# A change to a kernel

A Trainium2 kernel in Tile for eight cores. Each change is traced through the code before it is run; then its result is given, and at the end why.

## The inputs

From the reference program:

~~~python
D_MODEL = 1024
BATCH = 1
SEQ = 1024
DEPTH = 2
MEM_LEN = 256
N_BRANCH = 4
BRANCH_W = 512
BLOCK_Q = 128
A_GROUPS = 4
A_CHUNK = 128
A_GW = BRANCH_W // A_GROUPS
B_HEADS = 8
B_KV = 2
B_GQ = B_HEADS // B_KV
B_HD = 64
CMP_LEN = 32
CMP_STRIDE = 16
SEL_LEN = 64
SEL_N = 8
WIN = 256
C_HEADS = 8
C_HD = 64
M_HEADS = 4
M_HD = BRANCH_W // M_HEADS
ROPE_THETA = 10000.0
EPS = 1e-6
NEG = -1e30
BIG = 1e9
IN_SIZES = (
    BRANCH_W, BRANCH_W, BRANCH_W,
    B_HEADS * B_HD, B_KV * B_HD, B_KV * B_HD, B_KV * B_HD,
    B_KV * B_HD, B_KV * B_HD, B_KV * B_HD, B_HEADS * 3, BRANCH_W,
    C_HEADS * C_HD, C_HEADS * C_HD, C_HEADS * C_HD, C_HEADS, BRANCH_W,
    M_HEADS * M_HD, BRANCH_W,
)
D_IN = int(sum(IN_SIZES))
IN_SPLITS = tuple(int(c) for c in np.cumsum(IN_SIZES)[:-1])
kernel_name = 'hybrid_gmlp_nsa_fox_mem_block'
_drawn_inputs = setup_float32
def setup_float32(seed: int = 0) -> dict:
    key = jax.random.key(0)
    k = jax.random.split(key, 21)
    f32 = jnp.float32
    nrm = lambda kk, shape, sc: jax.random.normal(kk, shape, f32) * sc
    L, D = DEPTH, D_MODEL
    return {
        'x': nrm(k[0], (BATCH, SEQ, D), 1.0),
        'mem': nrm(k[1], (BATCH, MEM_LEN, D), 1.0),
        'w_in': nrm(k[2], (L, D, D_IN), D ** -0.5),
        'g_pre': 1.0 + nrm(k[3], (L, D), 0.02),
        'g_post': 1.0 + nrm(k[4], (L, D), 0.02),
        'g_mem': 1.0 + nrm(k[5], (L, D), 0.02),
        'w_mem_kv': nrm(k[6], (L, D, 2 * BRANCH_W), D ** -0.5),
        'a_ln_g': 1.0 + nrm(k[7], (L, BRANCH_W), 0.02),
        'a_ln_b': nrm(k[8], (L, BRANCH_W), 0.02),
        'a_ws': nrm(k[9], (L, A_GROUPS, A_CHUNK, A_CHUNK), A_CHUNK ** -0.5),
        'a_bs': 1.0 + nrm(k[10], (L, A_GROUPS, A_CHUNK), 0.1),
        'b_cmp_pos_k': nrm(k[11], (L, CMP_LEN, B_HD), 0.02),
        'b_cmp_w1_k': nrm(k[12], (L, CMP_LEN * B_HD, B_HD), (CMP_LEN * B_HD) ** -0.5),
        'b_cmp_w2_k': nrm(k[13], (L, B_HD, B_HD), B_HD ** -0.5),
        'b_cmp_pos_v': nrm(k[14], (L, CMP_LEN, B_HD), 0.02),
        'b_cmp_w1_v': nrm(k[15], (L, CMP_LEN * B_HD, B_HD), (CMP_LEN * B_HD) ** -0.5),
        'b_cmp_w2_v': nrm(k[16], (L, B_HD, B_HD), B_HD ** -0.5),
        'c_fbias': 2.0 + nrm(k[17], (L, C_HEADS), 0.5),
        'w_br': nrm(k[18], (L, N_BRANCH, BRANCH_W, D), BRANCH_W ** -0.5),
        'w_gate': nrm(k[19], (L, D, N_BRANCH, D), D ** -0.5),
        'w_o': nrm(k[20], (L, D, D), D ** -0.5),
    }
def setup_float32(seed=0):
    import zlib
    import numpy as np
    out = dict(_drawn_inputs(seed))
    spreads = {}
    factors = {'g_mem': 8.0,
     'a_ln_g': 30.481,
     'a_ln_b': 32.847,
     'b_cmp_pos_k': 64.0,
     'b_cmp_pos_v': 42.43,
     'a_bs': 4.124,
     'b_cmp_w1_k': 6.227,
     'b_cmp_w2_k': 6.236,
     'c_fbias': 3.513}
    for name, (base, spread) in spreads.items():
        noise = np.random.default_rng([zlib.crc32(name.encode()), seed]).standard_normal(out[name].shape)
        drawn = base * np.exp(spread * noise) if base else spread * noise
        out[name] = jnp.asarray(drawn.astype(out[name].dtype))
    for name, factor in factors.items():
        out[name] = (out[name] * factor).astype(out[name].dtype)
    return out
def setup_inputs():
    return {k: jnp.asarray(v).astype(jnp.bfloat16) for k, v in setup_float32(0).items()}
~~~

## The kernel

This version passes the check below. Parts that the changes do not touch are left out, as marked.

~~~python
import numpy as np
import ml_dtypes
from concourse import mybir
import concourse.bass as bass
BF = mybir.dt.bfloat16
F32 = mybir.dt.float32
I32 = mybir.dt.int32
AF = mybir.ActivationFunctionType
ALU = mybir.AluOpType
AX = mybir.AxisListType
NEG = -1e30
BIG = 1e9
EPS = 1e-6
GROUP = [list(range(8))]
CORES = ("core_a", "core_b", "hbm")
A_U, B_Q, B_KC, B_VC, B_KS, B_VS, B_KW, B_VW, B_G, B_Z = 0, 1536, 2048, 2176, 2304, 2432, 2560, 2688, 2816, 2840
C_Q, C_K, C_V, C_F, C_Z, M_Q = 3352, 3864, 4376, 4888, 4896, 5408
def input_shard_spec():
    return {
        "x": (None, CORES, None),
        "w_mem_kv": (None, None, CORES),
        "w_br": (None, None, None, CORES),
        "w_gate": (None, None, None, CORES),
    }
def _consts():
# ... lines 26 to 29 left out
    for m in range(128):
        if m % 64 < 32:
            rot[m + 32, m] = -1.0
        else:
            rot[m - 32, m] = 1.0
    mask_qk = np.where(f > p, NEG, 0.0)
# ... lines 36 to 52 left out
        rrow[r * 128:(r + 1) * 128, 96 + (r // 4) * 4:100 + (r // 4) * 4] = 1.0
    sel = np.zeros((2, 128, 64), np.float32)
    for g in range(2):
        sel[g, g * 64:(g + 1) * 64] = np.eye(64)
    s = np.arange(1024)[None, :]
    ind = (s // 64 == np.arange(16)[:, None]).astype(np.float32)
    esel = ind
    t = 512 + np.arange(4)[None, :, None] * 128 + np.arange(128)[:, None, None]
    cur = t // 64
    blk = np.arange(16)[None, None, :]
    forced = (blk == 0) | (blk == cur) | (blk == cur - 1)
    future = blk > cur
    ia = np.where(forced | future, 0.0, 1.0).reshape(128, 64)
    ib = np.where(forced, BIG, np.where(future, NEG, 0.0)).reshape(128, 64)
    cf = np.concatenate([tri01, np.ones((128, 128)), ia, ib], 1).astype(np.float32)
    g4 = (np.arange(512)[None, :] // 128 == np.arange(4)[:, None]).astype(np.float32)
    bf = ml_dtypes.bfloat16
    return cb1.astype(bf), cb2.astype(bf), esel.astype(bf), cf, g4.astype(bf), rrow, sel.astype(bf)
def weave(*gens):
    gens = list(gens)
    while gens:
        for g in list(gens):
            try:
                next(g)
            except StopIteration:
                gens.remove(g)
def take(g, n):
    for _ in range(n):
        next(g, None)
class K:
    T2 = {"junk", "h", "mp", "mpT", "fy", "nyw", "nys", "cmp", "cmp0", "cmp1", "mg", "mgt0", "mgt1", "mgt2", "mgt3", "ybT", "ycT", "nacc", "cpT", "cpn", "ya", "ym", "azs", "mzs", "vl", "mkvmine", "mq", "wsT", "kvr", "rx", "rc", "rs", "impm", "kt1", "kvs", "ga", "gq", "ge0", "ge1", "po0", "po1", "junkf", "P", "wPr", "sPa", "fPa", "sw", "sz", "fw"}
    SAME = {"yamA": "wm", "wo1": "wa2", "gt": "wa1", "wPT": "kvA", "memw": "kvA", "sPb": "ybA", "fPb": "ycA", "mgA": "hT", "wkv": "kvA", "xa0": "ycA", "xa1": "ybA"}
    gate_on = None
    def __init__(self, tc, ins, outs, P, PS):
        self.tc, self.nc, self.ins, self.out, self.P, self.PS = tc, tc.nc, ins, outs[0], P, PS
    def sb(self, shape, dt, name, bufs=1):
        tag = self.SAME.get(name, name)
        if name in self.T2:
            tag, bufs = "t2", 13
        return self.P.tile(list(shape), dt, name=name, tag=tag, bufs=bufs)
    def mm(self, dt=F32):
        n = 512 if dt == F32 else 1024
        return self.PS.tile([128, n], dt, name="mm", tag="mm", bufs=2)
    def big(self):
        return self.PS.tile([128, 1024], F32, name="big", tag="big", bufs=2)
    def small(self, dt=F32):
        n = 512 if dt == F32 else 1024
        return self.PS.tile([128, n], dt, name="small", tag="small", bufs=2)
    def mark(self):
        return len(self.nc.cur_bb.bb.instructions)
    def span(self, a, b=None, eng=None):
        return [i for i in list(self.nc.cur_bb.bb.instructions)[a:b] if eng is None or i.engine == eng]
    def hold(self, insts, behind, sync=False):
        info = mybir.DependencyInfo(mybir.DependencyClass.NoSync, mybir.DependencyReason.DATA)
        for i in insts:
            if i.engine == behind.engine and i.name != behind.name:
                self.tc.add_manual_dep(i, behind.name, info, reason="order")
    def ttr(self, out, a, b, op):
        self.nc.vector.tensor_tensor(out, a, b, op=op)
    def rsqrt16(self, v, n, name):
        nc = self.nc
        a = self.sb([128, n], F32, name + "a", 2)
        t = self.sb([128, n], F32, name + "t", 2)
# ... lines 116 to 123 left out
    def allgather(self, dst, src):
        with self.tc.collective(replica_groups=GROUP, shared_outs=[dst], sems=1) as cc:
            cc.remote_dma_broadcast_einops(dst, src, remote_sem=cc.sems[0], repeat="R p f -> S p R f")
            cc.wait_inc(cc.sems[0], 16, acquire=[dst])
    def alltoall(self, dst, src):
        with self.tc.collective(replica_groups=GROUP, shared_outs=[dst], sems=1) as cc:
            cc.remote_dma_broadcast_einops(dst, src, remote_sem=cc.sems[0], rearrange="R p S f -> S p R f")
            cc.wait_inc(cc.sems[0], 16, acquire=[dst])
    def load(self, out, in_):
        i = self.nc.sync.dma_start(out=out, in_=in_)
        if self.gate_on is not None:
            self.tc.add_manual_dep(i.ins, self.gate_on, mybir.DependencyInfo(mybir.DependencyClass.Sync, mybir.DependencyReason.DATA), reason="load behind exchange")
        return i
    def setup(self):
        nc, ins = self.nc, self.ins
# ... lines 139 to 169 left out
        E = mybir.EngineType
        self.engines = E.PE, E.DVE, E.Activation
        self.consts = cb2, e2, cf, g4, sel
    def heat(self, n, behind=None):
        ps = self.mm()
        for j in range(n):
            i = self.nc.tensor.matmul(ps[:], lhsT=self.blank[:, 0:128], rhs=self.blank[:], start=True, stop=True).ins
            if behind is not None:
                self.hold([i], behind)
    def consts_q(self):
        c2 = self.sb([128, 1024], BF, "c2")
        self.load(c2[:], self.nc.inline_tensor(self.consts[0], name="kc2")[:, :])
        self.cos, self.sin = c2[:, 0:512], c2[:, 512:1024]
    def consts_k(self):
        nc = self.nc
        cb2, e2, cfn, g4n, seln = self.consts
        self.sel = self.sb([128, 64], BF, "sel")
        self.Kb = self.sb([128, 1024], BF, "Kb")
        self.Kw = self.sb([128, 1024], BF, "Kw")
        self.load(self.sel[:], nc.inline_tensor(seln.reshape(256, 64), name="ksel")[bass.ds(self.grp * 128, 128), :])
        self.load(self.Kb[64:80, :], nc.inline_tensor(e2, name="ke2")[:, :])
        self.Qb = self.sb([128, 1024], BF, "Qb")
        self.Qw = self.sb([128, 1024], BF, "Qw")
        self.Qc = self.sb([128, 1024], BF, "Qc")
        self.Kc = self.sb([128, 1024], BF, "Kc")
        self.V = self.sb([128, 8, 3, 64], BF, "V")
        self.Kd = self.sb([128, 1040], BF, "Kd")
        nc.gpsimd.memset(self.Kd[:, 1024:1040], 0.0)
    def consts_rest(self):
        nc = self.nc
        cb2, e2, cfn, g4n, seln = self.consts
        cf = self.sb([128, 384], F32, "cf")
        self.g4 = self.sb([4, 512], BF, "g4")
        self.load(cf[:], nc.inline_tensor(cfn, name="kcf")[:, :])
        self.load(self.g4[:], nc.inline_tensor(g4n, name="kg4")[:, :])
        self.tri, self.ones = cf[:, 0:128], cf[:, 128:256]
        self.ia, self.ib = cf[:, 256:320], cf[:, 320:384]
    def load_kv(self, l):
        W = self.ins["w_in"][l].rearrange("(p t) n -> p t n", t=8)
        self.wkv = self.sb([128, 8, 768], BF, "wkv")
        self.load(self.wkv[:], W[:, :, B_KC:B_KC + 768])
    def load_a(self, l):
        ins = self.ins
        W = ins["w_in"][l].rearrange("(p t) n -> p t n", t=8)
        self.ws = self.sb([128, 4, 128], BF, "ws")
        self.load(self.ws[:], ins["a_ws"][l].rearrange("g t s -> t g s"))
        self.bs = self.sb([4, 128], BF, "bs")
        self.load(self.bs[:], ins["a_bs"][l])
        self.ln = self.sb([128, 2, 512], BF, "ln")
        self.load(self.ln[:, 0, :], ins["a_ln_g"][l].partition_broadcast(128))
        self.load(self.ln[:, 1, :], ins["a_ln_b"][l].partition_broadcast(128))
        self.wa = [None] * 3
        for j in (1, 0, 2):
            self.wa[j] = self.sb([128, 8, 512], BF, "wa%d" % j)
            self.load(self.wa[j][:], W[:, :, j * 512:(j + 1) * 512])
    def load_m(self, l):
        W = self.ins["w_in"][l].rearrange("(p t) n -> p t n", t=8)
        self.wm = self.sb([128, 8, 1024], BF, "wm")
        for c in (0, 512):
            self.load(self.wm[:, :, c:c + 512], W[:, :, M_Q + c:M_Q + c + 512])
    def cols(self, l, dst, off, n=64):
        W = self.ins["w_in"][l].rearrange("(p t) n -> p t n", t=8)
        self.load(dst, W[:, :, bass.ds(off, n)])
    def load_q(self, l):
        self.wt = self.sb([128, 8, 192], BF, "wt")
        self.cols(l, self.wt[:, :, 128:192], B_Q + self.pid * 64)
    def load_cmp(self, l, j):
        ins = self.ins
        if j == 0:
            self.w1 = self.sb([128, 32, 64], BF, "w1")
            self.w2 = self.sb([64, 2, 64], BF, "w2")
            self.pos = self.sb([32, 128], BF, "pos")
        n = "kv"[j]
        self.load(self.w1[j * 64:(j + 1) * 64], ins["b_cmp_w1_" + n][l].rearrange("(l d) e -> d l e", l=32))
        self.load(self.w2[:, j], ins["b_cmp_w2_" + n][l])
        self.load(self.pos[:, j * 64:j * 64 + 64], ins["b_cmp_pos_" + n][l])
    def load_rows(self, l):
        pid = self.pid
        wr = self.wr = self.sb([128, 8, 196], BF, "wr")
        self.cols(l, wr[:, :, 0:64], C_V + pid * 64)
        self.cols(l, wr[:, :, 64:128], C_Z + pid * 64)
        self.cols(l, wr[:, :, 128:192], B_Z + pid * 64)
        self.cols(l, wr[:, :, 192:195], B_G + pid * 3, 3)
        self.cols(l, wr[:, :, 195:196], C_F + pid, 1)
        self.cols(l, self.wt[:, :, 0:64], C_Q + pid * 64)
        self.cols(l, self.wt[:, :, 64:128], C_K + pid * 64)
        self.fb = self.sb([128, 1], BF, "fb")
        self.load(self.fb[:], self.ins["c_fbias"][l:l + 1, bass.ds(pid, 1)].partition_broadcast(128))
    def load_g(self, l):
        ins = self.ins
        self.wg = self.sb([128, 8, 4, 128], BF, "wg")[:]
        self.load(self.wg, ins["w_gate"][l].rearrange("(p t) n e -> p t n e", t=8))
    def load_up(self, l):
        ins = self.ins
        self.wam = self.sb([128, 2, 4, 128], BF, "wam")
        for j, n in enumerate((0, 3)):
            self.load(self.wam[:, j], ins["w_br"][l, n].rearrange("(p t) e -> p t e", t=4))
        self.wbc = self.sb([128, 2, 8, 128], BF, "wbc")
        for j, n in enumerate((1, 2)):
            for h in range(2):
                self.load(self.wbc[h * 64:(h + 1) * 64, j], ins["w_br"][l, n].rearrange("(r p) e -> p r e", p=64))
        self.gp = self.sb([128, 1024], BF, "gp")
        self.load(self.gp[:], ins["g_post"][l].partition_broadcast(128))
    def load_mem(self):
        nc, ins = self.nc, self.ins
        memw = self.sb([128, 3, 2048], BF, "memw")
        mem = self.mem = memw[:, 0].rearrange("p (j d) -> p j d", j=2)
        self.load(mem, ins["mem"][0].rearrange("(j p) d -> p j d", p=128))
        wk = self.wk = memw[:, 1].rearrange("p (l t e) -> p l t e", l=2, t=8)
        self.mT = memw[:, 2].rearrange("p (t m) -> p t m", t=8)
        gm = self.sb([128, 2, 8], BF, "gm")
        for l in range(2):
            self.load(wk[:, l], ins["w_mem_kv"][l].rearrange("(p t) e -> p t e", t=8))
            self.load(gm[:, l], ins["g_mem"][l].rearrange("(p t) -> p t", t=8))
        for l in range(2):
            nc.gpsimd.tensor_tensor(wk[:, l], wk[:, l], gm[:, l].unsqueeze(2).broadcast_to([128, 8, 128]), op=ALU.mult)
    def mem_kv(self):
        nc, mem, wk = self.nc, self.mem, self.wk
        ss = self.sb([128, 2], F32, "mss")
        junk = self.sb([128, 1024], BF, "junk")
        for j in range(2):
            nc.scalar.activation(junk[:], mem[:, j, :], AF.Square, accum_out=ss[:, j:j + 1])
        nc.vector.tensor_scalar(ss[:], ss[:], 1.0 / 1024, EPS, op0=ALU.mult, op1=ALU.add)
        r = self.rsqrt16(ss[:], 2, "mr")
        for j in range(2):
            nc.vector.tensor_scalar(mem[:, j, :], mem[:, j, :], r[:, j:j + 1], 1.0 / 16, op0=ALU.mult, op1=ALU.mult)
        mT = self.mT
        yield
        for j in range(2):
            pt = self.mm(BF)
            for t in range(8):
                nc.tensor.transpose(pt[:, t * 128:(t + 1) * 128], mem[:, j].rearrange("p (d t) -> p t d", t=8)[:, t, :], self.ident)
            nc.scalar.copy(mT[:, :, j * 128:(j + 1) * 128], pt[:].rearrange("p (t m) -> p t m", t=8))
            yield
        mine = self.sb([128, 2, 256], BF, "mkvmine")
        ps = self.mm()
        for l in range(2):
            for t in range(8):
                nc.tensor.matmul(ps[:, l * 256:(l + 1) * 256], lhsT=wk[:, l, t], rhs=mT[:, t, :], start=t == 0, stop=t == 7)
        nc.scalar.copy(mine[:].rearrange("p l m -> p (l m)"), ps[:])
        self.mkv = self.sb([128, 8, 512], BF, "mkv")
        self.allgather(self.mkv[:], mine[:].rearrange("p l m -> p (l m)"))
        yield
    def load_o(self, l):
        self.wo = []
        for hf in range(2):
            wo = self.sb([128, 8, 512], BF, "wo%d" % hf)
            self.load(wo[:], self.ins["w_o"][l].rearrange("(r p) n -> p r n", p=128)[:, :, hf * 512:(hf + 1) * 512])
            self.wo.append(wo)
    def mem_v(self):
        nc = self.nc
        self.mv = []
        for l in range(2):
            mv = self.sb([128, 2, 4, 128], BF, "mv%d" % l)
            pt = self.mm(BF)
            for mb in range(2):
                for h in range(4):
                    o = (mb * 4 + h) * 128
                    nc.tensor.transpose(pt[:, o:o + 128], self.mkv[:, 4 + h, l * 256 + mb * 128: l * 256 + mb * 128 + 128], self.ident)
            nc.scalar.copy(mv[:].rearrange("p a b c -> p (a b c)"), pt[:])
            self.mv.append(mv)
    def pre(self, l):
        nc, ins = self.nc, self.ins
        gpre = self.gpre[l]
        src = self.x
        if l == 0:
            src = self.xb
            self.sxx = self.sb([128, 1], F32, "sxx")
            junk = self.sb([128, 1024], BF, "junk")
            nc.scalar.activation(junk[:], src[:], AF.Square, accum_out=self.sxx[:])
            self.rx = self.rsqrt(self.sxx, 1.0 / 1024, 1, "rx0")
        h = self.sb([128, 1024], BF, "h")
        nc.vector.tensor_scalar(h[:, 0:512], src[:, 0:512], self.rx[:], None, op0=ALU.mult)
        nc.scalar.activation(h[:, 512:1024], src[:, 512:1024], AF.Copy, scale=self.rx[:])
        if l == 0:
            self.heat(13)
        pts = [self.small(BF), self.small(BF)]
        for t in (4, 0, 5, 1, 6, 2, 7, 3):
            i = nc.tensor.transpose(pts[t // 4][:, (t % 4) * 128:(t % 4 + 1) * 128], h[:].rearrange("p (d t) -> p t d", t=8)[:, t, :], self.ident)
        self.heat(6, i.ins)
        self.hT = self.sb([128, 8, 128], BF, "hT")
        for t in range(5, 8):
            nc.scalar.activation(self.hT[:, t], pts[1][:, (t - 4) * 128:(t - 3) * 128], AF.Copy, scale=gpre[:, t:t + 1])
        self.sent = nc.vector.tensor_tensor(self.hT[:, 0:4], pts[0][:, 0:512].rearrange("p (t m) -> p t m", t=4), gpre[:, 0:4].unsqueeze(2).broadcast_to([128, 4, 128]), op=ALU.mult)
        nc.vector.tensor_scalar(self.hT[:, 4], pts[1][:, 0:128], gpre[:, 4:5], None, op0=ALU.mult)
        self.hA = self.sb([128, 8, 8, 128], BF, "hA")
        self.allgather(self.hA[:].rearrange("p r t m -> p r (t m)"), self.hT[:].rearrange("p t m -> p (t m)"))
    def warm(self, func, n=24):
        w = self.sb([128, 1], F32, "warm")
        m = self.mark()
        i = self.nc.scalar.activation(w[:], self.eps[:, 0:1], func).ins
        for b in [j for j in self.span(0, m, i.engine) if j.bass_priority is not None][-n:]:
            self.hold([i], b)
    def rsqrt(self, v, scale, eps, name):
        nc = self.nc
# ... lines 365 to 368 left out
    def branch_a(self, l):
        nc = self.nc
        gel = [None, None]
        for j in (1, 0):
            gel[j] = self.sb([128, 512], F32, "ge%d" % j)
            pu = self.mm()
            for t in range(8):
                nc.tensor.matmul(pu[:], lhsT=self.hT[:, t], rhs=self.wa[j][:, t, :], start=t == 0, stop=t == 7)
            nc.scalar.activation(gel[j][:], pu[:], AF.Gelu_apprx_tanh)
            if j == 0:
# ... lines 379 to 381 left out
        for t in range(8):
            nc.tensor.matmul(pz[:], lhsT=self.hT[:, t], rhs=self.wa[2][:, t, :], start=t == 0, stop=t == 7)
        zs = self.sb([128, 512], BF, "azs")
        nc.scalar.activation(zs[:], pz[:], AF.Tanh, scale=0.5)
        nc.vector.scalar_tensor_tensor(zs[:], zs[:], 1.0, pz[:], op0=ALU.add, op1=ALU.mult)
        wsT = self.sb([128, 4, 128], BF, "wsT")
        pt = self.mm(BF)
# ... lines 389 to 411 left out
        yield
        self.yam = self.sb([128, 8, 128], BF, "yam")
        pt = self.mm(BF)
        for t in range(4):
            nc.tensor.transpose(pt[:, t * 128:(t + 1) * 128], y[:].rearrange("p (d t) -> p t d", t=4)[:, t, :], self.ident)
        nc.scalar.copy(self.yam[:, 0:4].rearrange("p t m -> p (t m)"), pt[:, 0:512])
    def branch_m(self, l):
        nc = self.nc
        pq = self.mm()
        for h in range(4):
            for t in range(8):
                nc.tensor.matmul(pq[:, h * 128:(h + 1) * 128], lhsT=self.wm[:, t, h * 128:(h + 1) * 128], rhs=self.hT[:, t], start=t == 0, stop=t == 7)
        q = self.sb([128, 4, 128], BF, "mq")
        nc.scalar.activation(q[:].rearrange("p h m -> p (h m)"), pq[:], AF.Copy, scale=128 ** -0.5)
        pz = self.mm()
        for t in range(8):
            nc.tensor.matmul(pz[:], lhsT=self.hT[:, t], rhs=self.wm[:, t, 512:1024], start=t == 0, stop=t == 7)
        zs = self.sb([128, 512], BF, "mzs")
        nc.scalar.activation(zs[:], pz[:], AF.Tanh, scale=0.5)
# ... lines 431 to 433 left out
        den = self.sb([128, 4], F32, "mden")
        p = self.sb([128, 4, 256], BF, "mp")
        for a in range(2):
            S = self.mm()
            for h in (2 * a, 2 * a + 1):
                nc.tensor.matmul(S[:, (h % 2) * 256:(h % 2 + 1) * 256], lhsT=q[:, h], rhs=self.mkv[:, h, l * 256:(l + 1) * 256], start=True, stop=True)
            nc.vector.tensor_reduce(nm[:, 2 * a:2 * a + 2], S[:].rearrange("p (h m) -> p h m", h=2), axis=AX.X, op=ALU.max, negate=True)
            for h in (2 * a, 2 * a + 1):
                nc.scalar.activation(p[:, h], S[:, (h % 2) * 256:(h % 2 + 1) * 256], AF.Exp, bias=nm[:, h:h + 1], accum_out=den[:, h:h + 1])
            yield
        pt = self.mm(BF)
        for h in range(4):
            for b in range(2):
                o = (h * 2 + b) * 128
                nc.tensor.transpose(pt[:, o:o + 128], p[:, h, b * 128:(b + 1) * 128], self.ident)
        pT = self.sb([128, 8, 128], BF, "mpT")
        nc.vector.tensor_copy(pT[:].rearrange("p a m -> p (a m)"), pt[:])
        yield
        O = self.mm()
        for h in range(4):
            for b in range(2):
                nc.tensor.matmul(O[:, h * 128:(h + 1) * 128], lhsT=pT[:, h * 2 + b], rhs=self.mv[l][:, b, h, :], start=b == 0, stop=b == 1)
        rd = self.sb([128, 4], F32, "mrd")
        nc.vector.reciprocal(rd[:], den[:])
        y = self.sb([128, 512], BF, "ym")
        self.ttr(y[:].rearrange("p (h d) -> p h d", h=4), O[:].rearrange("p (h d) -> p h d", h=4), rd[:].unsqueeze(2).broadcast_to([128, 4, 128]), ALU.mult)
        nc.vector.scalar_tensor_tensor(y[:], y[:], 0.5, zs[:], op0=ALU.mult, op1=ALU.mult)
        yield
        pt = self.mm(BF)
        for t in range(4):
            nc.tensor.transpose(pt[:, t * 128:(t + 1) * 128], y[:].rearrange("p (d t) -> p t d", t=4)[:, t, :], self.ident)
        nc.scalar.copy(self.yam[:, 4:8].rearrange("p t m -> p (t m)"), pt[:, 0:512])
        self.yamA = self.sb([128, 8, 8, 128], BF, "yamA")
        self.allgather(self.yamA[:].rearrange("p r t m -> p r (t m)"), self.yam[:].rearrange("p t m -> p (t m)"))
    def kv_own(self, l):
        nc = self.nc
        pp = [self.mm(), self.mm()]
        for ps, c, n in ((pp[0], 0, 512), (pp[1], 512, 256)):
            for t in range(8):
                nc.tensor.matmul(ps[:, 0:n], lhsT=self.hT[:, t], rhs=self.wkv[:, t, c:c + n], start=t == 0, stop=t == 7)
        kinds = [pp[0][:, 0:256], pp[0][:, 256:512], pp[1][:, 0:256]]
        rr = self.rr
        t1 = self.sb([128, 3, 128], F32, "kt1")
        t2 = self.sb([128, 3, 128], F32, "fy")
        kr = self.sb([128, 4, 128], BF, "kvr")
        own = self.sb([128, 768], BF, "kvs")
        for k in range(3):
            src = kinds[k][:, 0:128].rearrange("p (a j) -> p a j", j=32)
            self.ttr(t1[:, k].rearrange("p (a j) -> p a j", j=32), src, rr[:, 0:32].unsqueeze(1).broadcast_to([128, 4, 32]), ALU.mult)
            for h in range(2):
                self.ttr(t2[:, k].rearrange("p (a j) -> p a j", j=32)[:, h::2, :], src[:, 1 - h::2, :],
                         rr[:, 32 + h * 32:64 + h * 32].unsqueeze(1).broadcast_to([128, 2, 32]), ALU.mult)
            self.ttr(kr[:, k], t1[:, k], t2[:, k], ALU.add)
        nc.scalar.copy(kr[:, 3], pp[0][:, 128:256])
        for j in range(2):
            nc.scalar.copy(own[:, 512 + j * 128:640 + j * 128], kinds[1 + j][:, 128:256])
        pt = self.small(BF)
        for k in range(4):
            nc.tensor.transpose(pt[:, k * 128:(k + 1) * 128], kr[:, k], self.ident)
        self.sent = nc.scalar.copy(own[:, 0:512], pt[:, 0:512])
        self.kvA = self.sb([128, 8, 768], BF, "kvA")
        self.allgather(self.kvA[:], own[:])
    def kv_take(self):
        nc, kvA = self.nc, self.kvA
        for c in range(2):
            ps = self.mm()
            for o, k in ((0, 0), (64, 3)):
                nc.tensor.matmul(ps[o:o + 64, :], lhsT=self.sel[:], rhs=kvA[:, c * 4:(c + 1) * 4, k * 128:(k + 1) * 128], start=True, stop=True)
            (nc.vector.tensor_copy if c else nc.scalar.copy)(self.Kd[:, c * 512:(c + 1) * 512], ps[:])
        ps = self.big()
        for c in range(2):
            for o, k in ((0, 1), (64, 2)):
                nc.tensor.matmul(ps[o:o + 64, c * 512:(c + 1) * 512], lhsT=self.sel[:], rhs=kvA[:, c * 4:(c + 1) * 4, k * 128:(k + 1) * 128], start=True, stop=True)
        nc.scalar.copy(self.Kb[0:64, :], ps[0:64, :])
        nc.scalar.copy(self.Kw[0:64, :], ps[64:128, :])
        for j in range(2):
            nc.gpsimd.tensor_copy(self.V[:, :, 1 + j, :], kvA[:, :, bass.ds(512 + j * 128 + self.grp * 64, 64)])
    def compress_bias(self):
        nc = self.nc
        pt = self.small(BF)
        nc.tensor.transpose(pt[:, 0:32], self.pos[:], self.ident[0:32, 0:32])
        posT = self.sb([128, 32], BF, "posT")
        nc.vector.tensor_copy(posT[:], pt[:, 0:32])
        self.cb = self.sb([64, 2], F32, "cb")
        self.cbh = self.sb([64, 2], F32, "cbh")
        pb = [self.small(), self.small()]
        for lo in range(32):
            for j in range(2):
                h = slice(j * 64, j * 64 + 64)
                nc.tensor.matmul(pb[j][0:64, 0:1], lhsT=self.w1[h, lo, :], rhs=posT[h, lo:lo + 1], start=lo == 0, stop=lo == 31)
        for j in range(2):
            nc.vector.tensor_copy(self.cb[:, j:j + 1], pb[j][0:64, 0:1])
        nc.vector.tensor_scalar(self.cbh[:], self.cb[:], 0.5, None, op0=ALU.mult)
    def compress(self, l):
        nc = self.nc
        pc = [self.small(), self.small()]
        for lo in range(32):
            for j in range(2):
                h = slice(j * 64, j * 64 + 64)
                nc.tensor.matmul(pc[j][0:64, 0:64], lhsT=self.w1[h, lo, :], rhs=self.Kd[h, lo:lo + 1009:16], start=lo == 0, stop=lo == 31)
        hh = self.sb([64, 192], BF, "chh")
        th = self.sb([64, 128], F32, "cth")
        hb = self.sb([64, 128], F32, "chb")
        for j in range(2):
            s = slice(j * 64, j * 64 + 64)
            nc.scalar.activation(th[:, s], pc[j][0:64, 0:64], AF.Tanh, scale=0.5, bias=self.cbh[:, j:j + 1])
            nc.vector.tensor_scalar(hb[:, s], pc[j][0:64, 0:64], self.cb[:, j:j + 1], None, op0=ALU.add)
        nc.vector.scalar_tensor_tensor(hh[:, 0:128], th[:], 1.0, hb[:], op0=ALU.add, op1=ALU.mult)
        nc.vector.tensor_copy(hh[:, 128:192], hh[:, 64:128])
        p2 = self.small()
        nc.tensor.matmul(p2[0:64, 0:64], lhsT=self.w2[:, 0, :], rhs=hh[:, 0:64], start=True, stop=True)
        nc.tensor.matmul(p2[:, 64:128], lhsT=hh[:, 64:192], rhs=self.w2[:, 1, :], start=True, stop=True)
        self.kcmp = self.sb([64, 64], BF, "kcmp")
        self.vcmp = self.sb([128, 64], BF, "vcmp")
        nc.scalar.activation(self.kcmp[:], p2[0:64, 0:64], AF.Copy, scale=0.5)
        nc.scalar.activation(self.vcmp[:], p2[:, 64:128], AF.Copy, scale=0.5)
    def proj_q(self):
        nc, Qb = self.nc, self.Qb
        ps = self.mm()
        for t in range(8):
            for hf in range(2):
                nc.tensor.matmul(ps[hf * 64:hf * 64 + 64, :], lhsT=self.wt[:, t, 128:192], rhs=self.hA[:, hf * 4:(hf + 1) * 4, t, :], start=t == 0, stop=t == 7)
        xb = self.sb([128, 512], BF, "rx")
        self.qcopy = nc.scalar.activation(xb[:], ps[:], AF.Copy, scale=0.125)
        pr = self.small()
        nc.tensor.matmul(pr[:], lhsT=self.rot, rhs=xb[:], start=True, stop=True)
        xc = self.sb([128, 512], BF, "rc")
        rs = self.sb([128, 512], BF, "rs")
        self.ttr(xc[:], xb[:], self.cos, ALU.mult)
        self.ttr(rs[:], pr[:], self.sin, ALU.mult)
        for hf in range(2):
            h = slice(hf * 64, hf * 64 + 64)
            self.ttr(Qb[0:64, hf * 512:(hf + 1) * 512], xc[h], rs[h], ALU.add)
            nc.gpsimd.tensor_copy(self.Qw[0:64, hf * 512:(hf + 1) * 512], Qb[0:64, hf * 512:(hf + 1) * 512])
    def proj_rows(self):
        nc, V = self.nc, self.V
        zt = self.zs = self.sb([128, 8, 128], BF, "zt")
        self.gf = self.sb([128, 8, 4], F32, "gf")
        for b in range(4):
            pr = self.mm()
            for k in range(2):
                for t in range(8):
                    nc.tensor.matmul(pr[:, k * 256:k * 256 + 196], lhsT=self.hA[:, 2 * b + k, t, :], rhs=self.wr[:, t, :], start=t == 0, stop=t == 7)
            pv = pr[:].rearrange("p (k n) -> p k n", k=2)
            s2 = slice(2 * b, 2 * b + 2)
            nc.scalar.copy(V[:, s2, 0, :], pv[:, :, 0:64])
            nc.vector.tensor_copy(self.gf[:, s2, :], pv[:, :, 192:196])
            nc.scalar.activation(zt[:, s2, :], pv[:, :, 64:192], AF.Tanh, scale=0.5)
            nc.vector.scalar_tensor_tensor(zt[:, s2, :], zt[:, s2, :], 1.0, pv[:, :, 64:192], op0=ALU.add, op1=ALU.mult)
            yield
    def proj_c(self):
        nc = self.nc
        for hf in range(2):
            ps = self.mm()
            s = slice(hf * 512, (hf + 1) * 512)
            for t in range(8):
                nc.tensor.matmul(ps[:], lhsT=self.wt[:, t, 0:128], rhs=self.hA[:, hf * 4:(hf + 1) * 4, t, :], start=t == 0, stop=t == 7)
            nc.scalar.activation(self.Qc[0:64, s], ps[0:64, :], AF.Copy, scale=0.125)
            nc.scalar.copy(self.Kc[0:64, s], ps[64:128, :])
    def split(self, dst_hi, dst_lo, src, tmp, mul=1.0):
        nc = self.nc
        nc.vector.tensor_copy(dst_hi, src)
        self.ttr(tmp, src, dst_hi, ALU.subtract)
        nc.vector.tensor_copy(dst_lo, tmp)
    def scatter_rows(self, dst, X, blocks, n, copy):
        nc = self.nc
        w = blocks[-1] - blocks[0] + 1
        ps = self.big()
        for b in blocks:
            nc.tensor.matmul(ps[64:64 + n, b * 128:(b + 1) * 128], lhsT=X[:, b, 0:n], rhs=self.ident, start=True, stop=True)
        lo, hi = blocks[0] * 128, (blocks[-1] + 1) * 128
        copy(dst[64:64 + n, lo:hi], ps[64:64 + n, lo:hi])
    def attend(self, Q, Kt, rows, vi, name):
        nc = self.nc
# ... lines 608 to 611 left out
        def at(i):
            o = i * (i + 1) // 2
            return (pa, o) if i < 3 else (pb, o - 6)
        def turn(i, p):
            pt = self.small(BF)
# ... lines 617 to 620 left out
            if i % 2:
                nc.scalar.copy(d, pt[:, 0:(i + 1) * 128])
            else:
                nc.vector.tensor_copy(d, pt[:, 0:(i + 1) * 128])
        last = None
        for i in range(8):
            S = self.big()
# ... lines 628 to 640 left out
        O = self.small()
# ... lines 642 to 658 left out
    def fox_decay2(self):
# ... lines 660 to 671 left out
        X = self.sb([128, 8, 3], BF, "fX")
# ... lines 673 to 677 left out
        nc.vector.tensor_copy(X[:, :, 2], t1[:])
        self.scatter_rows(Kc, X, list(range(8)), 3, nc.scalar.copy)
        nc.gpsimd.memset(Qc[64:67, :], 1.0)
    def fox(self):
        nc = self.nc
        O, den = yield from self.attend(self.Qc, self.Kc, 67, 0, "f")
        rd = self.sb([128, 8], F32, "frd")
        nc.vector.reciprocal(rd[:], den[:])
        w = self.sb([128, 8, 64], F32, "fw")
        nc.vector.scalar_tensor_tensor(w[:], self.zs[:, :, 0:64], 0.5, rd[:].unsqueeze(2).broadcast_to([128, 8, 64]), op0=ALU.mult, op1=ALU.mult)
        yc = self.sb([128, 4, 2, 64], BF, "yc")
        Ov = O[:].rearrange("p (b d) -> p b d", d=64)
        for a in range(2):
            b4 = slice(a * 4, a * 4 + 4)
            self.ttr(yc[:, :, a, :], Ov[:, b4], w[:, b4], ALU.mult)
        self.ycA = self.sb([128, 8, 512], BF, "ycA")
        self.send_heads(yc, self.ycA, "ycT")
    def cmp_half(self, a):
        nc, Qb = self.nc, self.Qb
        S = self.small()
# ... lines 698 to 713 left out
    def nsa_scores(self):
        nc = self.nc
        p, r = self.cmp_half(1)
        self.ttr(p[:], p[:], r, ALU.mult)
        ib = self.sb([128, 4, 16], F32, "impb")
        nc.vector.tensor_reduce(ib[:], p[:].rearrange("p n (j k) -> p n j k", k=4), axis=AX.X, op=ALU.add)
        self.scored = nc.vector.tensor_tensor(ib[:, :, 1:16], ib[:, :, 1:16], p[:, :, 3:63:4], op=ALU.add)
        self.impA = self.sb([128, 8, 64], F32, "impA")
        self.allgather(self.impA[:], ib[:].rearrange("p n j -> p (n j)"))
        pn = self.pn = self.sb([128, 8, 64], BF, "cpn")
        nc.scalar.copy(pn[:, 4:8], p[:])
    def nsa_early(self):
        p, r = self.cmp_half(0)
        self.ttr(self.pn[:, 0:4], p[:], r, ALU.mult)
    def nsa_pick(self):
# ... lines 729 to 742 left out
        X = self.sb([128, 8, 16], BF, "nX")
# ... lines 744 to 748 left out
    def nsa_sel(self):
        nc = self.nc
        O, den = yield from self.attend(self.Qb, self.Kb, 80, 1, "s")
        rd = self.sb([128, 8], F32, "srd")
        nc.vector.reciprocal(rd[:], den[:])
        self.ttr(rd[:], rd[:], self.g[:, :, 1], ALU.mult)
        w = self.sb([128, 8, 64], F32, "sw")
        z = self.zs[:, :, 64:128]
        self.ttr(w[:], z, rd[:].unsqueeze(2).broadcast_to([128, 8, 64]), ALU.mult)
        self.ttr(self.acc[:], self.acc[:], z, ALU.mult)
        y = self.sb([128, 8, 64], F32, "sz")
        self.ttr(y[:], O[:].rearrange("p (b d) -> p b d", d=64), w[:], ALU.mult)
        yb = self.sb([128, 4, 2, 64], BF, "yb")
        for a in range(2):
            b4 = slice(a * 4, a * 4 + 4)
            self.ttr(yb[:, :, a, :], self.acc[:, b4], y[:, b4], ALU.add)
        self.ybA = self.sb([128, 8, 512], BF, "ybA")
        self.send_heads(yb, self.ybA, "ybT")
    def nsa_win(self):
        nc, Qw = self.nc, self.Qw
        mx = self.sb([128, 8], F32, "nmw")
        den = self.wden = self.sb([128, 8], F32, "wden")
        wPT = self.wPT = self.sb([128, 8, 3, 128], BF, "wPT")
        def turn(b, p):
            pt = self.small(BF)
            m = []
            for k in range(2):
                i = 2 * b + k
                for j in range(min(i, 2) + 1):
                    nc.tensor.transpose(pt[:, (k * 3 + j) * 128:(k * 3 + j + 1) * 128], p[:, k, j * 128:(j + 1) * 128], self.ident)
            pv = pt[:, 0:768].rearrange("p (k j m) -> p k j m", k=2, j=3)
            if b:
                nc.vector.tensor_copy(wPT[:, 2 * b:2 * b + 2], pv)
            else:
                nc.scalar.copy(wPT[:, 0, 0], pv[:, 0, 0])
                nc.scalar.copy(wPT[:, 1, 0:2], pv[:, 1, 0:2])
        last = None
        for b in range(4):
            W = self.big()
            p = self.sb([128, 2, 384], BF, "wPr")
            for k in range(2):
                i = 2 * b + k
                lo = max(0, i - 2)
                n = (i - lo + 1) * 128
                o = k * 512
                nc.tensor.matmul(W[:, o:o + n], lhsT=Qw[0:64, i * 128:(i + 1) * 128], rhs=self.Kw[0:64, lo * 128:(i + 1) * 128], start=True, stop=False)
                if i >= 2:
                    nc.tensor.matmul(W[:, o:o + 128], lhsT=self.ident, rhs=self.win_qk, start=False, stop=False)
                nc.tensor.matmul(W[:, o + n - 128:o + n], lhsT=self.ident, rhs=self.mask_qk, start=False, stop=True)
                if b == 0:
                    nc.vector.tensor_reduce(mx[:, i:i + 1], W[:, o:o + n], axis=AX.X, op=ALU.max, negate=True)
            if b > 0:
                nc.vector.tensor_reduce(mx[:, 2 * b:2 * b + 2], W[:].rearrange("p (k n) -> p k n", k=2)[:, :, 0:384], axis=AX.X, op=ALU.max, negate=True)
            for k in range(2):
                i = 2 * b + k
                n = (min(i, 2) + 1) * 128
                nc.scalar.activation(p[:, k, 0:n], W[:, k * 512:k * 512 + n], AF.Exp, bias=mx[:, i:i + 1], accum_out=den[:, i:i + 1])
            if last:
                turn(*last)
            last = (b, p)
            yield
        turn(*last)
    def nsa_cmp_win(self):
# ... lines 812 to 815 left out
        pt = self.small(BF)
# ... lines 817 to 828 left out
        O = self.small()
        for i in range(8):
            lo = max(0, i - 2)
            for j in range(lo, i + 1):
                nc.tensor.matmul(O[:, i * 64:(i + 1) * 64], lhsT=self.wPT[:, i, j - lo], rhs=self.V[:, j, 2, :], start=j == lo, stop=j == i)
        rd = self.sb([128, 8], F32, "wrd")
        nc.vector.reciprocal(rd[:], self.wden[:])
# ... lines 836 to 841 left out
        pt = self.small(BF)
# ... lines 843 to 847 left out
    def gates(self):
        nc = self.nc
        self.gt = self.sb([128, 4, 1024], BF, "gt")
        for n in (0, 3, 1, 2):
            for hf in range(2):
                ps = self.mm()
                for t in range(8):
                    nc.tensor.matmul(ps[:], lhsT=self.wg[:, t, n, :], rhs=self.hA[:, hf * 4:(hf + 1) * 4, t, :], start=t == 0, stop=t == 7)
                nc.scalar.activation(self.gt[:, n, hf * 512:(hf + 1) * 512], ps[:], AF.Tanh, scale=0.5)
                yield
    def merge(self):
        nc = self.nc
        mg = self.sb([128, 1024], BF, "mg")
        tt = [self.sb([128, 1024], BF, "mgt%d" % n) for n in range(4)]
        def gated(n, s, ps):
            nc.vector.scalar_tensor_tensor(tt[n][:, s], self.gt[:, n, s], 1.0, ps[:], op0=ALU.add, op1=ALU.mult)
        H = [slice(0, 512), slice(512, 1024)]
        for j, n in enumerate((0, 3)):
            for hf in range(2):
                ps = self.mm()
                for t in range(4):
                    nc.tensor.matmul(ps[:], lhsT=self.wam[:, j, t, :], rhs=self.yamA[:, hf * 4:(hf + 1) * 4, j * 4 + t, :], start=t == 0, stop=t == 3)
                gated(n, H[hf], ps)
        self.ttr(tt[0][:], tt[0][:], tt[3][:], ALU.add)
        for j, A in ((0, self.ybA), (1, self.ycA)):
            pp = [self.mm(), self.mm()]
            for r in range(8):
                for hf in range(2):
                    h = slice(hf * 64, hf * 64 + 64)
                    i = nc.tensor.matmul(pp[hf][:], lhsT=self.wbc[h, j, r, :], rhs=A[h, r, :], start=r == 0, stop=r == 7)
            for hf in range(2):
                gated(j + 1, H[hf], pp[hf])
                d = mg if j == 1 else tt[0]
                self.ttr(d[:, H[hf]], tt[0][:, H[hf]], tt[j + 1][:, H[hf]], ALU.add)
        self.heat(16, i.ins)
        self.mgA = self.sb([128, 8, 128], BF, "mgA")
        self.alltoall(self.mgA[:], mg[:].rearrange("p (s m) -> p s m", s=8))
    def post(self, l):
        nc = self.nc
        ss = self.sb([128, 2], F32, "oss")
        so = self.sb([128, 2], F32, "oso")
        sx = self.sb([128, 2], F32, "osx")
        self.warm(AF.Sqrt)
        po = []
        late = []
        for hf in range(2):
            ps = self.mm()
            s = slice(hf * 512, (hf + 1) * 512)
            for r in range(8):
                last = nc.tensor.matmul(ps[:], lhsT=self.mgA[:, r, :], rhs=self.wo[hf][:, r, :], start=r == 0, stop=r == 7)
            junk = self.sb([128, 512], BF, "junk")
            nc.scalar.activation(junk[:], ps[:], AF.Square, accum_out=ss[:, hf:hf + 1])
            o = self.sb([128, 512], F32, "po%d" % hf)
            self.ttr(o[:], ps[:], self.gp[:, s], ALU.mult)
            po.append(o)
            if l == 0 and hf == 1:
                self.heat(14, last.ins)
            if l == 0:
                junk = self.sb([128, 512], BF, "junk")
                i = nc.scalar.activation(junk[:], o[:], AF.Square, accum_out=so[:, hf:hf + 1])
                junk = self.sb([128, 512], F32, "junkf")
                j = nc.vector.tensor_tensor_reduce(junk[:], o[:], self.x[:, s], 1.0, 0.0, ALU.mult, ALU.add, sx[:, hf:hf + 1])
                late = [i.ins, j.ins]
        total = self.sb([128, 1], F32, "osum")
        i = nc.vector.tensor_tensor(total[:], ss[:, 0:1], ss[:, 1:2], op=ALU.add).ins
        m = self.mark()
        r = self.rsqrt(total, 1.0 / 1024, 4, "or")
        self.hold(late, i)
        self.hold(late, self.span(m)[0])
        if l == 0:
            self.ttr(so[:, 0:1], so[:, 0:1], so[:, 1:2], ALU.add)
            nc.vector.tensor_scalar(sx[:, 0:1], sx[:, 0:1], sx[:, 1:2], 2.0, op0=ALU.add, op1=ALU.mult)
            v = self.sb([128, 1], F32, "ov")
            nc.vector.scalar_tensor_tensor(v[:], so[:, 0:1], r[:], sx[:, 0:1], op0=ALU.mult, op1=ALU.add)
            nc.vector.scalar_tensor_tensor(v[:], v[:], r[:], self.sxx[:], op0=ALU.mult, op1=ALU.add)
            nc.vector.tensor_scalar(v[:], v[:], 0.0, None, op0=ALU.max)
            self.rx = self.rsqrt(v, 1.0 / 1024, 1, "rx1")
            for hf in range(2):
                s = slice(hf * 512, (hf + 1) * 512)
                nc.vector.scalar_tensor_tensor(self.x[:, s], po[hf][:], r[:], self.x[:, s], op0=ALU.mult, op1=ALU.add)
            return
        xo = self.sb([128, 1024], BF, "xb")
        xa = [self.sb([128, 8, 512], BF, "xa%d" % hf) for hf in range(2)]
        for hf in range(2):
            s = slice(hf * 512, (hf + 1) * 512)
            nc.vector.scalar_tensor_tensor(xo[:, s], po[hf][:], r[:], self.x[:, s], op0=ALU.mult, op1=ALU.add)
        with self.tc.collective(replica_groups=GROUP, shared_outs=[a[:] for a in xa], sems=2) as cc:
            for hf in range(2):
                cc.remote_dma_broadcast_einops(xa[hf][:], xo[:, hf * 512:(hf + 1) * 512], remote_sem=cc.sems[hf], repeat="R p f -> S p R f")
            for hf in range(2):
                cc.wait_inc(cc.sems[hf], 16, acquire=[xa[hf][:]])
        for hf in range(2):
            nc.sync.dma_start(out=self.out[0].rearrange("(r p) d -> p r d", p=128)[:, :, hf * 512:(hf + 1) * 512], in_=xa[hf][:])
class Layer(K):
    def layer(self, l):
        PE, DVE, ACT = self.engines
        A, M, G, S, F, R, W = self.branch_a(l), self.branch_m(l), self.gates(), self.nsa_sel(), self.fox(), self.proj_rows(), self.nsa_win()
        MEM = self.mem_kv() if l == 0 else iter(())
        self.load_kv(l)
        if l == 1:
            self.load_q(l)
        self.pre(l)
        if l == 0:
            self.gate_on = self.sent.ins.name
            self.load_q(l)
            self.consts_q()
        else:
            self.load_cmp(l, 0)
            self.load_cmp(l, 1)
            self.load_rows(l)
            self.load_a(l)
        self.kv_own(l)
        if l == 1:
            take(A, 1)
            self.compress_bias()
        else:
            self.gate_on = self.sent.ins.name
            self.consts_k()
            self.load_cmp(l, 0)
            self.load_cmp(l, 1)
            self.load_rows(l)
            self.consts_rest()
        self.load_g(l)
        self.proj_q()
        if l == 1:
            take(A, 1)
        m = self.mark()
        self.kv_take()
        took = self.span(m, None, PE)[-1]
        if l == 0:
            self.compress_bias()
        self.compress(l)
        self.nsa_scores()
        if l == 0:
            self.gate_on = self.scored.ins.name
            self.load_a(l)
            self.load_mem()
        m = self.mark()
        take(R, 9)
        self.proj_c()
        self.fox_decay()
        self.hold(self.span(m, None, PE), took)
        m = self.mark()
        self.nsa_pick()
        lastp = self.span(m, None, PE)[-1]
        m = self.mark()
        self.nsa_early()
        self.fox_decay2()
        self.load_m(l)
        self.load_up(l)
        take(S, 1)
        take(G, 1)
        take(S, 1)
        if l == 0:
            take(A, 1)
        for j in range(8):
            take(F, 1)
            take(S, 1)
            if j < 5:
                take(G, 1)
            if j < 4:
                take(A, 1)
            if l == 1:
                take(M, 1)
            elif j < 3:
                take(MEM, 1)
            else:
                if j == 3:
                    take(MEM, 1)
                    self.mem_v()
                take(M, 2)
            if j in ((1, 2, 3, 4) if l else (3, 4, 5)):
                take(W, 1)
            if j == 3:
                self.load_o(l)
            if j == 5:
                weave(W)
                self.nsa_cmp_win()
        weave(S, M, A)
        weave(F, G)
        later = self.span(m)
        for b in (self.picked.ins, lastp):
            self.hold(later, b)
        self.merge()
        self.post(l)
        self.gate_on = None
def kernel(tc, ins, outs):
    with tc.sbuf_pool(name="sb", bufs=1) as P, tc.psum_pool(name="ps", bufs=1) as PS:
        k = Layer(tc, ins, outs, P, PS)
        k.setup()
        for l in range(2):
            k.layer(l)
~~~

## The check

Each version is built for the chip and then run in the instruction-level simulator with its race detector on. The run must end, and the outputs must be finite and agree with the reference within bounds. A version can fail by a data race, a semaphore race, a deadlock, NaN or inf, wrong values, a read of memory that it has not written, or a refusal by the build. The simulator fills memory that was never written with NaN and refuses most reads of bytes that still belong to an earlier tile. Tile gives a tile its slot at its first write; tiles of one tag take their slots in the order in which the code first writes them, while other ready work may be reordered; a deadlock over slots is found when the kernel is built.

## Change 1, to the kernel above

~~~diff
--- before.py
+++ after.py
@@ -81,7 +81,7 @@
         next(g, None)
 class K:
     T2 = {"junk", "h", "mp", "mpT", "fy", "nyw", "nys", "cmp", "cmp0", "cmp1", "mg", "mgt0", "mgt1", "mgt2", "mgt3", "ybT", "ycT", "nacc", "cpT", "cpn", "ya", "ym", "azs", "mzs", "vl", "mkvmine", "mq", "wsT", "kvr", "rx", "rc", "rs", "impm", "kt1", "kvs", "ga", "gq", "ge0", "ge1", "po0", "po1", "junkf", "P", "wPr", "sPa", "fPa", "sw", "sz", "fw"}
-    SAME = {"yamA": "wm", "wo1": "wa2", "gt": "wa1", "wPT": "kvA", "memw": "kvA", "sPb": "ybA", "fPb": "ycA", "mgA": "hT", "wkv": "kvA", "xa0": "ycA", "xa1": "ybA"}
+    SAME = {"yamA": "wm", "wo0": "wa0", "wo1": "wa2", "wPT": "kvA", "memw": "kvA", "sPb": "ybA", "fPb": "ycA", "mgA": "hT", "wkv": "kvA", "xa0": "ycA", "xa1": "ybA"}
     gate_on = None
     def __init__(self, tc, ins, outs, P, PS):
         self.tc, self.nc, self.ins, self.out, self.P, self.PS = tc, tc.nc, ins, outs[0], P, PS
@@ -210,7 +210,6 @@
         self.load(self.wkv[:], W[:, :, B_KC:B_KC + 768])
     def load_a(self, l):
         ins = self.ins
-        W = ins["w_in"][l].rearrange("(p t) n -> p t n", t=8)
         self.ws = self.sb([128, 4, 128], BF, "ws")
         self.load(self.ws[:], ins["a_ws"][l].rearrange("g t s -> t g s"))
         self.bs = self.sb([4, 128], BF, "bs")
@@ -219,9 +218,10 @@
         self.load(self.ln[:, 0, :], ins["a_ln_g"][l].partition_broadcast(128))
         self.load(self.ln[:, 1, :], ins["a_ln_b"][l].partition_broadcast(128))
         self.wa = [None] * 3
-        for j in (1, 0, 2):
-            self.wa[j] = self.sb([128, 8, 512], BF, "wa%d" % j)
-            self.load(self.wa[j][:], W[:, :, j * 512:(j + 1) * 512])
+    def load_wa(self, l, j):
+        W = self.ins["w_in"][l].rearrange("(p t) n -> p t n", t=8)
+        self.wa[j] = self.sb([128, 8, 512], BF, "wa%d" % j)
+        self.load(self.wa[j][:], W[:, :, j * 512:(j + 1) * 512])
     def load_m(self, l):
         W = self.ins["w_in"][l].rearrange("(p t) n -> p t n", t=8)
         self.wm = self.sb([128, 8, 1024], BF, "wm")
@@ -306,7 +306,7 @@
         for l in range(2):
             for t in range(8):
                 nc.tensor.matmul(ps[:, l * 256:(l + 1) * 256], lhsT=wk[:, l, t], rhs=mT[:, t, :], start=t == 0, stop=t == 7)
-        nc.scalar.copy(mine[:].rearrange("p l m -> p (l m)"), ps[:])
+        self.mkvsent = nc.scalar.copy(mine[:].rearrange("p l m -> p (l m)"), ps[:])
         self.mkv = self.sb([128, 8, 512], BF, "mkv")
         self.allgather(self.mkv[:], mine[:].rearrange("p l m -> p (l m)"))
         yield
@@ -462,7 +462,7 @@
         pt = self.mm(BF)
         for t in range(4):
             nc.tensor.transpose(pt[:, t * 128:(t + 1) * 128], y[:].rearrange("p (d t) -> p t d", t=4)[:, t, :], self.ident)
-        nc.scalar.copy(self.yam[:, 4:8].rearrange("p t m -> p (t m)"), pt[:, 0:512])
+        self.yamsent = nc.scalar.copy(self.yam[:, 4:8].rearrange("p t m -> p (t m)"), pt[:, 0:512])
         self.yamA = self.sb([128, 8, 8, 128], BF, "yamA")
         self.allgather(self.yamA[:].rearrange("p r t m -> p r (t m)"), self.yam[:].rearrange("p t m -> p (t m)"))
     def kv_own(self, l):
@@ -878,7 +878,7 @@
             for hf in range(2):
                 gated(j + 1, H[hf], pp[hf])
                 d = mg if j == 1 else tt[0]
-                self.ttr(d[:, H[hf]], tt[0][:, H[hf]], tt[j + 1][:, H[hf]], ALU.add)
+                self.mgsent = nc.vector.tensor_tensor(d[:, H[hf]], tt[0][:, H[hf]], tt[j + 1][:, H[hf]], op=ALU.add)
         self.heat(16, i.ins)
         self.mgA = self.sb([128, 8, 128], BF, "mgA")
         self.alltoall(self.mgA[:], mg[:].rearrange("p (s m) -> p s m", s=8))
@@ -943,19 +943,25 @@
         PE, DVE, ACT = self.engines
         A, M, G, S, F, R, W = self.branch_a(l), self.branch_m(l), self.gates(), self.nsa_sel(), self.fox(), self.proj_rows(), self.nsa_win()
         MEM = self.mem_kv() if l == 0 else iter(())
+        if l == 1:
+            self.gate_on = self.mkvsent.ins.name
+            self.load_q(l)
+            self.load_cmp(l, 0)
+            self.load_cmp(l, 1)
+            self.load_rows(l)
+            self.load_a(l)
+            self.load_wa(l, 1)
+            self.gate_on = self.yamsent.ins.name
         self.load_kv(l)
         if l == 1:
-            self.load_q(l)
+            self.gate_on = self.mgsent.ins.name
+            self.load_g(l)
+            self.load_wa(l, 0)
         self.pre(l)
         if l == 0:
             self.gate_on = self.sent.ins.name
             self.load_q(l)
             self.consts_q()
-        else:
-            self.load_cmp(l, 0)
-            self.load_cmp(l, 1)
-            self.load_rows(l)
-            self.load_a(l)
         self.kv_own(l)
         if l == 1:
             take(A, 1)
@@ -967,7 +973,7 @@
             self.load_cmp(l, 1)
             self.load_rows(l)
             self.consts_rest()
-        self.load_g(l)
+            self.load_g(l)
         self.proj_q()
         if l == 1:
             take(A, 1)
@@ -975,13 +981,18 @@
         self.kv_take()
         took = self.span(m, None, PE)[-1]
         if l == 0:
+            m = self.mark()
             self.compress_bias()
+            self.hold(self.span(m, None, PE), took)
         self.compress(l)
         self.nsa_scores()
+        self.gate_on = self.scored.ins.name
         if l == 0:
-            self.gate_on = self.scored.ins.name
+            self.load_mem()
             self.load_a(l)
-            self.load_mem()
+            self.load_wa(l, 1)
+            self.load_wa(l, 0)
+        self.load_wa(l, 2)
         m = self.mark()
         take(R, 9)
         self.proj_c()
@@ -996,27 +1007,32 @@
         self.load_m(l)
         self.load_up(l)
         take(S, 1)
+        take(MEM, 1)
         take(G, 1)
         take(S, 1)
-        if l == 0:
-            take(A, 1)
         for j in range(8):
             take(F, 1)
             take(S, 1)
             if j < 5:
                 take(G, 1)
-            if j < 4:
-                take(A, 1)
-            if l == 1:
-                take(M, 1)
-            elif j < 3:
-                take(MEM, 1)
-            else:
+            if l == 0:
+                if j == 0:
+                    take(MEM, 2)
+                if j == 1:
+                    take(A, 2)
+                    take(MEM, 1)
+                if j > 1:
+                    take(A, 1)
                 if j == 3:
                     take(MEM, 1)
                     self.mem_v()
-                take(M, 2)
-            if j in ((1, 2, 3, 4) if l else (3, 4, 5)):
+                if j > 2:
+                    take(M, 2)
+            else:
+                if j < 4:
+                    take(A, 1)
+                take(M, 1)
+            if j in ((1, 2, 3, 4) if l else (2, 3, 4, 5)):
                 take(W, 1)
             if j == 3:
                 self.load_o(l)
~~~

### Trace

1. Hunks in order.
   - `SAME`: `"gt": "wa1"` is removed, so `gt` gets its own tag. `"wo0": "wa0"` is added.
   - `load_a` loses its three `wa` loads, and a new `load_wa(l, j)` holds one of them.
   - `mem_kv`, `branch_m` and `merge` gain the names `mkvsent`, `yamsent` and `mgsent`.
   - `layer` start, l=1: `load_q`, `load_cmp`, `load_rows`, `load_a` and `load_wa(1)` are gated on `mkvsent`, `load_kv` on `yamsent`, and `load_g` and `load_wa(0)` on `mgsent`.
   - `load_g` now runs at its old place only for l=0.
   - l=0 `compress_bias` is held behind `took`.
   - `gate_on = scored` applies to both layers. `load_mem` goes before `load_a`, and `load_wa(l, 2)` comes last.
   - The weave order for l=0 changes: MEM earlier, A later, W from j=2.

2. Space. `gt` is 4*1024*2 = 8192 bytes per partition and used to sit in `wa1`, also 8*512*2 = 8192. `wo0` had its own 8192 and now sits in `wa0`, 8192. One 8 KiB tag goes and one comes, so the sum is unchanged.

3. Slot order of `wa0`: wa0(l0), wo0(l0), wa0(l1), wo0(l1).
   - wo0(l0) is written by `load_o(0)` at j=3 and needs the readers of wa0(l0) done. Those are matmuls of `branch_a`, which in l=0 is taken twice at j=1, once at j=2 and once at j=3 before `load_o`.
   - wa0(l1) needs `post(0)` done, which reads `self.wo[hf][:, r, :]`. `post(0)` is emitted before `layer(1)` and needs no layer 1 load.
   - wo0(l1) comes at j=3 of layer 1, after A has been taken 2+4 times.
   Each release precedes the next claim in the code, so no cycle forms here.

4. Slot order of `wa1` is wa1(l0), wa1(l1). The tag no longer waits for `merge`, which read `gt`. `wa2` is wa2(l0), wo1(l0), wa2(l1), wo1(l1). wa2(l1) is loaded after `nsa_scores` of layer 1, after `post(0)`. Closed.

5. Does layer 1 read `self.wa[2]` while it is still `None`? `load_a` sets `self.wa = [None] * 3`, and `load_wa(1, 2)` follows `nsa_scores`, after two `take(A, 1)`. The printed part reads `self.wa[j]` for j=1, then 0, then `self.wa[2]`. The yields between them lie in left-out lines 379 to 381. If there is one yield per loop trip, take 1 reads `wa[1]`, take 2 `wa[0]`, take 3 `wa[2]`. Layer 1 issues `load_wa(1, 1)` and `load_wa(1, 0)` before `pre`, so the first two are present on any placing. The third cannot be settled from printed lines; nothing printed contradicts it.

6. Slot order of `kvA`: wkv(l0), kvA(l0), memw, wPT(l0), wkv(l1), kvA(l1), wPT(l1).
   - Could W from j=2 claim wPT while memw is still needed? `nsa_win` writes wPT in `turn(*last)`, first on its second take, which is j=3. The last readers of memw are the `wk`/`mT` matmuls in the fourth section of `mem_kv`.
   - MEM takes: 1 before the loop (section 1), 2 at j=0 (the two transposes), 1 at j=1 (matmuls, `mkvsent`, allgather), 1 at j=3 (end).
   So memw is released by code two trips earlier.

7. `mem_kv` section 1 reads `self.mem` and `self.wk`. `load_mem()` runs after `nsa_scores`, before `take(MEM, 1)`. `mem_v` at j=3 reads `self.mkv`, created at j=1. M is first taken at j=3 after `mem_v`. For l=1, MEM is `iter(())` and `next(g, None)` returns. Closed.

8. Does M's last section meet `self.yam` before A has created it in layer 0?
   - M has at least four printed yields, so its final section runs at take 5 or later. Takes are 1-2 at j=3, 3-4 at j=4 and 5-6 at j=5, so j=5 is the earliest trip.
   - A's cumulative takes are 2 (j=1), 3, 4, 5 (j=4), 6 (j=5).
   - In the passing order A had five takes by j=3 and none until `weave(S, M, A)`, while M had ten. With a handful of sections M ended before the weave, so `self.yam` existed within five A takes.
   Five takes are now reached at j=4, one trip before M needs it.

9. `t2` has 13 slots. The new overlap is A after take 4 with M after take 2 at j=3.
   - Live across that point: cpn, sPa, fPa, one `P` each for S and F, one wPr, mq, mzs, mp, which is nine, plus A's carried tiles.
   - Layer 1 at j=1 has the same pair, A 4 and M 2, with S and F live and W allocating just after M, so the same sum occurs there.
   - MEM's `junk` and `mkvmine` are dead by j=3: `mkvmine` is last read by its allgather at j=1.
   A's carried tiles are partly unseen, so the margin cannot be counted exactly.

10. PSUM. Printed sections of `mem_kv`, `gates` and `nsa_win` allocate `mm`, `small` or `big` and finish reading within the section. `S` in `branch_m` is read by `Exp` before its yield. W at j=2 uses `big` and `small` beside S and F, as layer 1 does at j=1 to 4. No printed new third holder appears.

11. Early layer 1 loads, checked against the last readers of the old tiles: wt (`proj_q`, `proj_c`), w1/w2/pos (`compress_bias`, `compress`), wr (`proj_rows`), ws/bs/ln (A of layer 0), wg (`gates`). All are emitted in layer 0, whose generators are exhausted by the two weaves. Python names are rebound only after that, so no layer 0 code picks up a layer 1 tile. Tile's tracking orders each load after those reads. wkv(l1) also waits for wPT(l0), read in `nsa_cmp_win` of layer 0.

12. Gates. `mkvsent`, `yamsent` and `mgsent` come from `nc.scalar.copy` and `nc.vector.tensor_tensor`, the calls that already gave `sent` and `scored` their `.ins.name`. `mgsent` ends as the j=1, hf=1 add, the last write of `mg`. Is there a loop through a gate? Each gate is a layer 0 instruction and each gated load is used only in layer 1. The later `scored` gate of layer 1 covers wa2, wm, wam, wbc, gp and wo, none of which is read before `nsa_scores`. Gate edges point backward only. The Trainium skill's DMA page says issue order on a queue does not order completion; here Tile's semaphores order every use, so nothing leans on the queue.

13. The hold of `compress_bias` behind `took`. Its `small` tiles come after `pr` of `proj_q` and before `pc` of `compress`; `kv_take` uses only `mm` and `big`. `took` therefore needs none of the held instructions. `m` is set again before `take(R, 9)`, so the later span is unaffected.

14. Collectives in layer 0: the `mkv` allgather moves from j=3 to j=1, in the same place on every core, into a tag of its own. `yamA` in `wm` still follows M's projections. `mgA` in `hT` still follows the A and M reads, since both end before `merge`. Ordered.

15. Weighing. No printed line gives a wrong value, an unwritten read or a cycle. The riskiest new access is wo0(l0) landing in `wa0` and wa0(l1) after it; it closes with the wa0 matmuls of A before `load_o`, and with `self.wo[hf]` in `post(0)` before `load_wa(l, 0)`. What remains open is the unseen yield placing in `branch_a` and the `t2` margin, both possible rather than shown. The forecast is a pass.

Verdict before the run: it passes the check (chance of passing: 82 in 100).

### Result

The version passed the check.

## Why change 1 passed

A near version deadlocked:

~~~text
concourse.bass_interp.DeadlockException: Deadlock detected!
Tile gt_757 (needed by I-767, InstActivation from kernel.py::856) is waiting for a slot of tag 'wa1' of pool 'sb' (bufs=1); all of that tag's slots are held by wa1_516.
Tile mm_807 (needed by I-808, InstMatmult from kernel.py::301) is waiting for a slot of tag 'mm' (without tag= or offset=, a tile's tag is its name) of pool 'ps' (bufs=2); all of that tag's slots are held by mm_758, mm_797.
Tile big_978 (needed by I-980, InstMatmult from kernel.py::794) is waiting for a slot of tag 'big' (without tag= or offset=, a tile's tag is its name) of pool 'ps' (bufs=2); all of that tag's slots are held by big_905, big_915.
[cut]
~~~

From that version to this one:

~~~diff
--- before.py
+++ after.py
@@ -82,5 +82,5 @@
 class K:
     T2 = {"junk", "h", "mp", "mpT", "fy", "nyw", "nys", "cmp", "cmp0", "cmp1", "mg", "mgt0", "mgt1", "mgt2", "mgt3", "ybT", "ycT", "nacc", "cpT", "cpn", "ya", "ym", "azs", "mzs", "vl", "mkvmine", "mq", "wsT", "kvr", "rx", "rc", "rs", "impm", "kt1", "kvs", "ga", "gq", "ge0", "ge1", "po0", "po1", "junkf", "P", "wPr", "sPa", "fPa", "sw", "sz", "fw"}
-    SAME = {"yamA": "wm", "wo1": "wa2", "gt": "wa1", "wPT": "kvA", "memw": "kvA", "sPb": "ybA", "fPb": "ycA", "mgA": "hT", "wkv": "kvA", "xa0": "ycA", "xa1": "ybA"}
+    SAME = {"yamA": "wm", "wo0": "wa0", "wo1": "wa2", "wPT": "kvA", "memw": "kvA", "sPb": "ybA", "fPb": "ycA", "mgA": "hT", "wkv": "kvA", "xa0": "ycA", "xa1": "ybA"}
     gate_on = None
     def __init__(self, tc, ins, outs, P, PS):
@@ -951,11 +951,11 @@
             self.load_rows(l)
             self.load_a(l)
-            self.load_wa(l, 0)
+            self.load_wa(l, 1)
             self.gate_on = self.yamsent.ins.name
         self.load_kv(l)
         if l == 1:
             self.gate_on = self.mgsent.ins.name
-            self.load_wa(l, 1)
             self.load_g(l)
+            self.load_wa(l, 0)
         self.pre(l)
         if l == 0:
~~~

The easiest place to break was layer 0's weave. `take(G, 1)` now runs three times (before the loop, at j=0 and at j=1) before A is first taken, at j=1, and `take(MEM, 2)` at j=0 also comes before A. All three use tag `mm`, which has two slots.

The near version kept `"gt": "wa1"`. Its message says `gt_757` waits for the slot held by `wa1_516`, which is freed only when the matmuls of `branch_a` have read `self.wa[1]`. Until then the activation in `gates` cannot write `gt`, so the gate's `ps` stays held. The message names `mm_758` and `mm_797` as holders and `mm_807` as the waiter. Likely the holders are the two gate trips and the waiter the first transpose of `mem_kv`. A's `pu` comes later in the `mm` order, so A never frees `wa1`. The `big` line is likely a follow-on.

The rules are that same-tag tiles are first written in code order and that a tile keeps its slot until its readers finish, as the task text and the message show. Dropping `"gt": "wa1"` lets `gt` be written before A. `"wo0": "wa0"` pays back the 8192 bytes.

The earlier kernel had the `gt` alias too, but one G trip was followed by layer 0's `take(A, 1)`, whose `pu` could use the second `mm` slot.

On a chip. No chip run of this version is shown, and a pass in the simulator leaves that open.

The trace in hindsight. The outcome was right, but the trace missed the main risk. Step 4 saw that `gt` leaves `wa1`, yet never that `gt`, had it stayed there, would have waited for A while gate tiles held both `mm` slots. Step 10 found no new third holder without asking whether the gate activation could stall. Step 15 named `wo0` in `wa0` as the riskiest access instead.

Two steps are false in a detail. Step 11 says "whose generators are exhausted by the two weaves"; those run only S, M, A, F and G. R ends in `take(R, 9)`, W in `weave(W)` at j=5, and MEM in its fifth take. Step 10 says that W at j=2 uses `big` and `small`; that first take in layer 0 uses only `big`, since `last` is still `None`, and `small` comes with `turn` at j=3.

Steps 5, 8 and 9 rest on unseen lines of `branch_a`, and step 9 also on `attend`. The pass settles their doubts about yield placing, `yam` and the `t2` margin.

To carry over. When a weave moves one generator ahead of another, check every tag that the earlier one's output shares with a tile the later one still reads, and count which PSUM slots the stalled output keeps from that reader.
